# A change to a kernel

A Trainium2 kernel in raw Bass. Each change is traced through the code before it is run; then its result is given, and at the end why.

## The inputs

From the reference program:

~~~python
D_MODEL = 1024
BATCH = 1
SEQ = 512
DEPTH = 2
DEC_BATCH = 8
DEC_SEQ = 8
PAST_LEN = 2048
PAGE_SIZE = 128
D_MIX = D_MODEL
HEAD_DIM = 64
D_ATTN = D_MIX // 2
N_HEADS_A = D_ATTN // HEAD_DIM
ROPE_THETA = 500000.0
IDX_HEADS = 8
IDX_DIM = 64
TOPK_MAX = 256
Q_BLOCK = 128
D_POOL = D_MIX // 4
POOL_WINDOWS = (2, 4, 8, 16)
N_POOL_GROUPS = len(POOL_WINDOWS)
POOL_GROUP_DIM = D_POOL // N_POOL_GROUPS
POOL_STATE = max(POOL_WINDOWS) - 1
D_SGU = D_MIX - D_ATTN - D_POOL
SGU_HEADS = 4
SGU_HEAD_DIM = D_SGU // SGU_HEADS
CHUNK = 128
EPS = 1e-6
NEG_INF = -1e30
IN_SPLIT = (D_ATTN, D_ATTN, D_ATTN, IDX_HEADS * IDX_DIM, IDX_DIM, IDX_HEADS, D_ATTN,
            D_POOL, D_POOL, D_SGU, D_SGU, D_SGU)
IN_OFFSETS = tuple(int(o) for o in np.cumsum(IN_SPLIT)[:-1])
D_IN = int(sum(IN_SPLIT))
kernel_name = 'hybrid_dsa_pool_sgu_decode_step'
_drawn_inputs = setup_inputs
def setup_inputs(seed: int = 0) -> dict:
    key = jax.random.key(seed)
    ks = jax.random.split(key, 16)
    f32 = jnp.float32
    n_pages = PAST_LEN // PAGE_SIZE
    n_used = DEC_BATCH * n_pages
    n_pool = (n_used * 5) // 4
    page_table = jax.random.permutation(ks[0], n_pool)[:n_used].reshape(DEC_BATCH, n_pages).astype(jnp.int32)
    nrm = lambda k, s: jax.random.normal(k, s, f32)
    x_prompt = nrm(ks[1], (BATCH, SEQ, D_MODEL))
    x_sample = nrm(ks[2], (DEC_BATCH, DEC_SEQ, D_MODEL))
    cache_k = nrm(ks[3], (DEPTH, n_pool, PAGE_SIZE, N_HEADS_A, HEAD_DIM))
    cache_v = nrm(ks[4], (DEPTH, n_pool, PAGE_SIZE, N_HEADS_A, HEAD_DIM))
    cache_kidx = nrm(ks[5], (DEPTH, n_pool, PAGE_SIZE, IDX_DIM))
    state_pool = nrm(ks[6], (DEPTH, DEC_BATCH, POOL_STATE, D_POOL))
    norm_pre = 1.0 + 0.05 * nrm(ks[7], (DEPTH, D_MODEL))
    w_in = nrm(ks[8], (DEPTH, D_MODEL, D_IN)) * D_MODEL ** -0.5
    pool_w = nrm(ks[9], (DEPTH, N_POOL_GROUPS, POOL_GROUP_DIM, POOL_GROUP_DIM)) * POOL_GROUP_DIM ** -0.5
    pool_scale = 1.0 + 0.1 * nrm(ks[10], (DEPTH, D_POOL))
    sgu_w = nrm(ks[11], (DEPTH, SGU_HEADS, CHUNK, CHUNK)) * CHUNK ** -0.5
    sgu_b = 1.0 + 0.05 * nrm(ks[12], (DEPTH, SGU_HEADS, CHUNK))
    sgu_norm = 1.0 + 0.05 * nrm(ks[13], (DEPTH, D_SGU))
    w_out = nrm(ks[14], (DEPTH, D_MIX, D_MODEL)) * D_MIX ** -0.5
    norm_post = 1.0 + 0.05 * nrm(ks[15], (DEPTH, D_MODEL))
    return {'x_prompt': x_prompt, 'x_sample': x_sample, 'cache_k': cache_k, 'cache_v': cache_v,
            'cache_kidx': cache_kidx, 'state_pool': state_pool, 'page_table': page_table,
            'norm_pre': norm_pre, 'w_in': w_in, 'pool_w': pool_w, 'pool_scale': pool_scale,
            'sgu_w': sgu_w, 'sgu_b': sgu_b, 'sgu_norm': sgu_norm, 'w_out': w_out, 'norm_post': norm_post}
def setup_inputs(seed=0):
    import zlib
    import numpy as np
    out = dict(_drawn_inputs(seed))
    spreads = {}
    factors = {}
    for name, (base, spread) in spreads.items():
        noise = np.random.default_rng([zlib.crc32(name.encode()), seed]).standard_normal(out[name].shape)
        drawn = base * np.exp(spread * noise) if base else spread * noise
        out[name] = __import__('jax').numpy.asarray(drawn.astype(out[name].dtype))
    for name, factor in factors.items():
        out[name] = (out[name] * factor).astype(out[name].dtype)
    return out
~~~

## The kernel

This version passes the check below. Parts that the changes do not touch are left out, as marked.

~~~python
from contextlib import ExitStack
import numpy as np
import concourse.bass as bass
from concourse import mybir
F32 = mybir.dt.float32
I32 = mybir.dt.int32
ALU = mybir.AluOpType
ACT = mybir.ActivationFunctionType
AX_X = mybir.AxisListType.X
D = 1024
DEPTH = 2
SEQ = 512
NB, TQ = 8, 8
# ... lines 14 to 26 left out
NROW = SEQ + NS
PT_TILES = SEQ // P
ST = PT_TILES
# ... lines 30 to 33 left out
PAIRS = NB // 2
NCH = NPG // 4
RING = 8
BITS = 31
HW = NS // 2
KI0, KIW = 2048, 72
CHUNKS = (("qi", 1536, 512), ("q", 0, 512), ("k", 512, 512), ("v", 1024, 512),
          ("xg", 2632, 512), ("gc", 3656, 256), ("uv", 3144, 512), ("ga", 2120, 512))
CHUNK = {name: (i, c0, n) for i, (name, c0, n) in enumerate(CHUNKS)}
NW = len(CHUNKS) + 2
W_PIECES = {0: (("o", 4, 0), ("o", 4, 1), ("o", 4, 1)),
# ... lines 45 to 47 left out
            6: (("z", "gc", 0), ("z", "gc", 1), ("z", "gc", 1)),
            7: (("z", "uv", 4), ("z", "uv", 4), ("z", "uv", 0)),
            8: (("z", "ga", 0), ("z", "ga", 0), ("z", "ga", 1)),
            9: (("o", 1, 0), ("o", 1, 0), ("o", 2, 0))}
FIRST_TURNS = {("z", "qi", 0): 2}
# ... lines 53 to 58 left out
SEARCH_ROWS = (2 * ((_N // TQ) % PAIRS) + _N // HW) * TQ + _N % TQ
def _pack():
    parts = []
    def add(name, a):
# ... lines 63 to 67 left out
        parts.append(full)
# ... lines 69 to 72 left out
    for rt in range(PT_TILES):
# ... lines 74 to 81 left out
    for w in WINDOWS:
        inside = (s <= t) & (s > t - w)
        band.append(inside / w - (s == t))
        first = inside / np.minimum(w, t + 1) - (s == t)
        band0.append(first[:, :16])
        prev.append((((s - P) > t - w) / w)[:, :16])
        sb, sj = np.divmod(np.arange(NB * NSTATE), NSTATE)
        tb, tt = np.divmod(np.arange(NS), TQ)
        st_.append((sb[:, None] == tb[None]) & (sj[:, None] - NSTATE > tt[None] - w))
        st_[-1] = st_[-1] / w
        same = tb[:, None] == tb[None]
        new.append((same & (tt[:, None] <= tt[None]) & (tt[:, None] > tt[None] - w)) / w - np.eye(NS))
    add("band", np.stack(band, 1))
    add("band0", np.stack(band0, 1))
    add("prev", np.stack(prev, 1))
    add("pstate", np.stack(st_, 1))
    add("pnew", np.stack(new, 1))
    add("causal", np.where(t <= s, 0.0, -BIG))
    add("upper", (s <= t) * 1.0)
    r = np.arange(NS)
    b_, t_ = r // TQ, r % TQ
    new = np.where((b_[:, None] == b_[None]) & (t_[None] <= t_[:, None]), 0.0, -BIG)
    add("newmask", new[SEARCH_ROWS])
    pr = np.arange(P)
    add("ownhead", ((pr[:, None] // TQ) % (H // 2) == np.arange(H // 2)[None]) * 1.0)
    own_row = (pr[:, None] // NS == np.arange(16)[None] // TQ) & (pr[:, None] % TQ == np.arange(16)[None] % TQ)
    half = (pr // HW) % 2
    add("target", np.concatenate([own_row & (half == e)[:, None] for e in range(2)], 1) * 1.0)
    add("spread", (np.arange(P)[:, None] == t_[None]) * 1.0)
    add("block", (b_[:, None] == b_[None]) * 1.0)
    add("powers", np.tile(2.0 ** np.arange(BITS - 1, -1, -1)[None], (P, 1)))
    return np.concatenate(parts, 1)
CONSTS = _pack()
_ROW = np.arange(P)
SELECTORS = np.stack([SEARCH_ROWS[:, None] == 16 * p + ((_ROW // NS) * TQ + _ROW % TQ)[None]
                      for p in range(NB // 2)], 1).reshape(NS, -1).astype(np.float32)
SELECTORS = np.tile(SELECTORS, (2, 1))
BIT_TABLE = np.tile(np.append(1 << np.arange(BITS - 1, -1, -1), 0).astype(np.int32)[None], (P, 1))
HEADS = [(i, h) for i in range(PT_TILES) for h in range(H)]
SI = [(j, p) for j in range(NCH + 1) for p in range(PAIRS)]
MASK_PARTS = ((0, 1), (2, 3), (4,))
def _order():
    s = []
    def z(name, *tiles):
        s.extend(("z", name, rt) for rt in tiles)
    def rope(name, *tiles):
        s.extend(("rope", name, rt) for rt in tiles)
    def turned(name, *tiles):
        s.extend(("T", name, rt) for rt in tiles)
    def pi(i):
        s.extend(("pi", i, h) for h in range(H))
    def step(name, p, j):
        if name == "V":
            s.append(("turn", p, j))
        s.append((name, p, j))
    def pi(i):
        s.extend(("pi", i, h) for h in range(H))
    def masks(p, *parts):
        s.extend(("mask", p, n) for n in parts)
    def heads(m):
        if m < len(HEADS) // 2:
            s.extend(("qk", n) for n in (2 * m, 2 * m + 1))
            s.extend(("hexp", n) for n in (2 * m, 2 * m + 1))
    def weights(m):
        if m >= 0:
            s.extend(("pt", n) for n in (2 * m, 2 * m + 1))
    z("qi", ST)
    z("ki", ST)
    rope("qi", ST)
    rope("ki", ST)
    z("qi", 0)
    turned("qiT", ST)
    turned("kiT", ST)
    s.append(("x", 3))
    turned("whs", ST)
    s.append(("norm", 4))
    z("qi", 1)
# ... lines 159 to 246 stand in the diff
        7: ([("z", "ga", 1), ("gate", 0)], [("K", 3, 2), ("ln scale", ST), ("ln scale", 0), ("gaT", 0), ("yo", 1)]),
        8: ([("pool", ST)], [("pool w", ST), ("ln scale", 1), ("pool", 0), ("V", 2, 1), ("turn", 2, 2), ("pool w", 0)]),
        9: ([("z", "ga", 2)], [("K", 3, 3), ("pool", 1), ("gate", 1), ("yT", 0), ("pool w", 1), ("ln scale", 2)]),
        10: ([("o", 0)], [("V", 2, 2), ("turn", 2, 3), ("gaT", 1), ("ln scale", 3), ("snew", 3)]),
        11: ([("z", "ga", ST)], [("mask", 3, 0), ("pool", 2), ("mask", 3, 1), ("V", 2, 3), ("turn", 2, 4), ("pool w", 2),
# ... lines 252 to 258 stand in the diff
    for m in range(len(HEADS) // 2 + 1):
        heads(m)
        s += filler[m][0]
        weights(m - 1)
        s += filler[m][1]
        if m > 0:
            s.append(("pv", m - 1))
    s += [("V", 3, 3), ("turn", 3, 4), ("o", 3), ("V", 3, 4), ("od", 3), ("yo", 3), ("sT",), ("o", ST)]
    return s
ORDER = _order()
def _act_uses(step):
    kind = step[0]
    if kind in ("z", "pi", "snew"):
        return [step]
    if kind == "o":
        return [step + (0,)]
    if kind == "si":
        return [("si",) + SI[step[1]]]
    if kind == "K":
        return [("s",) + step[1:]]
    if kind == "turn":
        return [("pT",) + step[1:]]
    return []
def _dve_uses(step):
    kind = step[0]
    if kind == "T":
        return [step[1:]]
    if kind == "mask":
        return [("mk", step[1], n) for n in MASK_PARTS[step[2]]]
    if kind == "pool":
        return [("pl", step[1]), ("sg", step[1])]
    if kind == "pool w":
        return [("py", step[1])]
    if kind == "x":
        return [("x", RTO[step[1]], kh) for kh in range(2)]
    if kind == "sT":
        return [("gaTs",), ("yTs",)]
    if kind in ("yo", "qk", "pt", "gaT", "yT"):
        return [step]
    return []
ACT_USES = [u for step in ORDER for u in _act_uses(step)] + [("o", rt, 1) for rt in RTO]
DVE_USES = (
    [("x", rt, kh) for rt in RTO[:3] for kh in range(2)]
    + [u for step in ORDER for u in _dve_uses(step)]
)
ACT_NO = {u: n for n, u in enumerate(ACT_USES)}
DVE_NO = {u: n for n, u in enumerate(DVE_USES)}
NA, ND = len(ACT_USES), len(DVE_USES)
ACT_FULL = {u: sum(v[0] != "s" for v in ACT_USES[:n + 1]) for n, u in enumerate(ACT_USES)}
NF = max(ACT_FULL.values())
Z_STEPS = {name: [t[2] for t in ORDER if t[:2] == ("z", name)] for name in [c[0] for c in CHUNKS] + ["ki"]}
ROPED = {t[1:]: n + 1 for n, t in enumerate(t for t in ORDER if t[0] == "rope")}
NROPE = len(ROPED)
RELU = {t: n for n, t in enumerate(t for t in ORDER if t[0] in ("si", "pi", "turn"))}
PI = {t: n for n, t in enumerate(t for t in ORDER if t[0] == "pi")}
def _groups():
    out, first = [], {}
    for t in ORDER:
        if t[0] == "si":
            j, p = SI[t[1]]
            if j < NCH and p % 2 == 0:
                out.append(("ki", j, p))
            first[t] = len(out) - 1
        elif t[0] in ("K", "V") and t[2] < NCH:
            first[t] = len(out)
# ... lines 324 to 327 left out
LANDED = [16 * (8 if g[0] == "ki" else 2) for g in GROUPS]
# ... lines 329 to 331 left out
def build(nc, x_prompt, x_sample, k_pages_t, v_pages_n, kidx_t, state_pool, page_order, norm_pre_t, w_in, pool_w,
# ... lines 333 to 336 left out
    with ExitStack() as ctx:
# ... lines 338 to 341 left out
        bank = [ctx.enter_context(nc.psum_tensor(f"bank{i}", [P, 512], F32)) for i in range(4)]
# ... lines 343 to 364 left out
        V = vt[:, :].rearrange("p (t d) -> p t d", t=5)
# ... lines 366 to 394 left out
        gr = sb("gr", 5120)
        OB = [gr[:, 2560 + 512 * i:2560 + 512 * (i + 1)] for i in range(2)]
        GA = gr[:, 0:2560].rearrange("p (t d) -> p t d", t=5)
        YP = gr[:, 2560:3840].rearrange("p (t d) -> p t d", t=5)
        YS = gr[:, 3840:5120].rearrange("p (t d) -> p t d", t=5)
        small = sb("small", 1344)
        QC = small[:, 0:256].rearrange("p (c n) -> p c n", c=NC4)
        YOS = QC
        KNT = small[:, 256:512].rearrange("p (c n) -> p c n", c=NC4)
        QIB = small[:, 512:1024].rearrange("p (p2 b h q) -> p p2 b h q", p2=4, b=2, h=H)
        QIBf = small[:, 512:1024].rearrange("p (p2 n) -> p p2 n", p2=4)
        WHS = small[:, 1024:1280].rearrange("p (b n) -> p b n", b=NB)
        KINT = small[:, 1280:1344]
# ... lines 408 to 412 left out
        repb = sb("repb", PAIRS * P, mybir.dt.bfloat16)
        REP = repb[:, :].rearrange("p (a n) -> p a n", a=PAIRS)
# ... lines 415 to 425 left out
        bits = sb("bits", BITS + 1, I32)
# ... lines 427 to 466 left out
        init_done, pw_zeroed = sem("init_done"), sem("pool_w_zeroed")
# ... lines 468 to 470 left out
        roped = sem("roped")
        qi2_ready = sem("qi2_ready")
        wexp_ready = sem("wexp_ready")
        rs_pe, rs_dve = sem("relu_used_by_tensor"), sem("relu_used_by_vector")
# ... lines 475 to 517 left out
        def _(sp):
# ... lines 519 to 533 left out
            for l in range(DEPTH):
                for g, what in enumerate(GROUPS):
# ... lines 536 to 540 left out
                    if what[0] != "ki":
# ... lines 542 to 546 left out
                    if what[0] == "ki":
                        load_indexer_keys(sp, mybir.EngineType.SP, l, g, 0, group_in)
                    else:
                        cache = k_pages_t if what[0] == "K" else v_pages_n
# ... lines 551 to 563 left out
        def _(pool):
# ... lines 565 to 599 left out
            def load_small(l):
                if l > 0:
                    pool.wait_ge(dve_free, dve_no(l - 1, "yT", 3) + 1)
# ... lines 603 to 616 left out
            pool.dma_start(r2[:, 0:PAIRS * P], selectors).then_inc(const_in, 16)
# ... lines 618 to 623 left out
            for l in range(DEPTH):
# ... lines 625 to 627 left out
                store(kidx_prompt[l, 0], kidx_sample[l].rearrange("b t d -> (b t) d"), lambda rt: ZB[0:rows(rt), rt, 0:HD],
                      roped, lambda rt: l * NROPE + ROPED["ki", rt], st_ki)
# ... lines 630 to 634 left out
                store(v_prompt[l, 0].rearrange("s h d -> s (h d)"), v_sample[l].rearrange("b t h d -> (b t) (h d)"),
                      lambda rt: V[0:rows(rt), rt, :], act_free, lambda rt: act_no(l, "z", "v", rt) + 1, st_v)
# ... lines 637 to 648 left out
                pool.wait_ge(out_full, (l + 1) * PAIRS)
                pool.dma_start(GPOST, norm_post[l:l + 1, :].partition_broadcast(P)).then_inc(gpost_in, 16)
                if l + 1 < DEPTH:
                    pool.wait_ge(act_full, act_fulls(l, "z", "qi", 3))
# ... lines 653 to 655 left out
                    load_kw(l + 1)
                    for g in range(4):
                        load_odd_keys(l + 1, g)
                    load_small(l + 1)
                    load_w(l + 1, 1)
            pool.wait_ge(st_k, 16 * 5 * DEPTH)
            pool.wait_ge(st_v, 16 * 5 * DEPTH)
            pool.wait_ge(st_ki, 16 * 5 * DEPTH)
            pool.wait_ge(st_xb, 16 * 9 * DEPTH)
            pool.wait_ge(st_state, 16 * DEPTH)
            pool.wait_ge(st_cv, 16 * DEPTH)
            for i in range(5):
                pool.wait_ge(st_x[i], 16 * DEPTH)
        @block.scalar
        def _(act):
            def full(l, *u):
                act.wait_ge(act_full, act_fulls(l, *u))
                return act_banks[act_no(l, *u) % 2]
            def relu_buffer(l, t):
                n = RELU[t]
                if n < 2:
                    act.wait_ge(dve_full, dve_no(l, "qiT", ST) + 1)
                else:
                    t2 = [x for x in RELU if RELU[x] == n - 2][0]
                    if t2[0] == "si":
                        act.wait_ge(rs_pe, l * len(SI) + t2[1] + 1)
                    elif t2[0] == "pi":
                        act.wait_ge(rs_dve, l * len(PI) + PI[t2] + 1)
                    elif t2[2] < NCH:
                        act.wait_ge(group_used, l * NG + GROUP["V", t2[1], t2[2]] + 4)
                    else:
                        act.wait_ge(out_full, l * PAIRS + t2[1] + 1)
                return RS[n % 2]
            def evac_z(l, name, rt):
                m = rows(rt)
                b = full(l, "z", name, rt)
                if name == "ki":
                    nc.scalar.activation(ZB[0:m, rt, 0:HD], b[0:m, 0:HD], ACT.Copy)
                    nc.scalar.activation(WI[0:m, rt, :], b[0:m, HD:HD + H], ACT.Copy, scale=float(H) ** -0.5).then_inc(act_free, 1)
                elif rt == ST:
                    lo, hi = b[0:NS, :], b[NS:2 * NS, :]
                    if name == "xg":
                        nc.scalar.activation(ZA[0:m, rt, 0:DP], lo[:, 0:DP], ACT.Copy)
                        nc.scalar.activation(YP[0:m, rt, :], hi[:, 0:DP], ACT.Silu).then_inc(act_free, 1)
                    else:
                        w = CHUNK[name][2] // 2
                        dst = {"qi": ZA, "q": ZA, "k": ZB, "v": V, "uv": ZB, "gc": YS, "ga": GA}[name]
                        f = ACT.Silu if name in ("gc", "ga") else ACT.Copy
                        nc.scalar.activation(dst[0:m, rt, 0:w], lo[:, 0:w], f)
                        nc.scalar.activation(dst[0:m, rt, w:2 * w], hi[:, 0:w], f).then_inc(act_free, 1)
                elif name == "xg":
                    nc.scalar.activation(ZA[0:m, rt, 0:DP], b[0:m, 0:DP], ACT.Copy)
                    nc.scalar.activation(YP[0:m, rt, :], b[0:m, DP:2 * DP], ACT.Silu).then_inc(act_free, 1)
                elif name == "gc":
                    nc.scalar.activation(YS[0:m, rt, :], b[0:m, 0:DP], ACT.Silu).then_inc(act_free, 1)
                elif name == "ga":
                    nc.scalar.activation(GA[0:m, rt, :], b[0:m, :], ACT.Silu).then_inc(act_free, 1)
                else:
                    dst = {"qi": ZA, "q": ZA, "k": ZB, "v": V, "uv": ZB}[name]
                    nc.scalar.activation(dst[0:m, rt, :], b[0:m, :], ACT.Copy).then_inc(act_free, 1)
            def norm(l, i):
                rt = RTO[i]
                m = rows(rt)
                act.wait_ge(x_in[rt], 16 if l == 0 else 32)
                if l > 0:
                    act.wait_ge(x_new, (l - 1) * 5 + i + 1)
# ... lines 722 to 727 stand in the diff
                for s in ORDER:
                    if s[0] == "norm":
                        norm(l, s[1])
                    elif s[0] == "z":
                        name, rt = s[1:]
                        if name == "qi" and rt == ST and l > 0:
                            act.wait_ge(st_xb, 16 * 9 * l)
                        elif name == "ki" and rt == ST and l > 0:
                            act.wait_ge(dve_free, dve_no(l - 1, "yT", 3) + 1)
                        elif name == "q":
                            act.wait_ge(dve_full, dve_no(l, "qiT", rt) + 1)
                            if rt == ST:
                                act.wait_ge(qi2_ready, l + 1)
                        elif name == "k" and rt == ST:
                            act.wait_ge(st_ki, 16 * 5 * (l + 1))
                            act.wait_ge(st_cv, 16 * l)
                            act.wait_ge(dve_full, dve_no(l, "kiT", 0) + 1)
                        elif name == "v" and rt == ST and l > 0:
                            act.wait_ge(st_v, 16 * 5 * l)
                        elif name == "xg" and rt == ST:
                            act.wait_ge(dve_full, dve_no(l, "qT", 3) + 1)
                        elif name == "uv" and rt == ST:
                            act.wait_ge(st_k, 16 * 5 * (l + 1))
                            act.wait_ge(dve_full, dve_no(l, "kT", 3) + 1)
                        evac_z(l, name, rt)
                        if l == 0 and s == ("z", "ki", ST):
                            norm(0, 2)
                            norm(0, 3)
                    elif s[0] == "si":
                        j, p = SI[s[1]]
                        full(l, "si", j, p)
                        b = si_banks[s[1] % 2]
                        r = relu_buffer(l, s)
                        m, w = (P, 256) if j < NCH else (NS, NS)
                        nc.scalar.activation(r[0:m, 0:2 * w].rearrange("p (r n) -> p r n", r=2), b[0:m, :, 0:w], ACT.Relu)\
                            .then_inc(act_free, 1)
                    elif s[0] == "pi":
                        i, h = s[1:]
                        w = (i + 1) * P
                        b = full(l, "pi", i, h)
                        r = relu_buffer(l, s)
                        nc.scalar.activation(r[:, 0:w], b[:, 0:w], ACT.Relu).then_inc(act_free, 1)
                    elif s[0] == "K":
                        p, j = s[1:]
                        if l > 0 and j == 0 and p < 2:
                            act.wait_ge(x_new, l * 5)
                        act.wait_ge(group_used, l * NG + GROUP[s] + 4)
                        b = act_banks[act_no(l, "s", p, j) % 2]
                        nc.scalar.activation(SHC[p % 2][:, j * 512:(j + 1) * 512], b[:, :], ACT.Copy).then_inc(act_free, 1)
                    elif s[0] == "snew":
                        b = full(l, "snew", s[1])
                        nc.scalar.activation(SHN[s[1] % 2], b[:, 0:NS], ACT.Copy).then_inc(act_free, 1)
                    elif s[0] == "exp":
                        i = s[1] % 2
                        act.wait_ge(smax_ready, l * PAIRS + s[1] + 1)
                        nc.scalar.activation(SHC[i], SHC[i], ACT.Exp, bias=MXN[:, i:i + 1], scale=HD ** -0.5,
                                             accum_out=ESUM[:, 2 * i:2 * i + 1])
                        nc.scalar.activation(SHN[i], SHN[i], ACT.Exp, bias=MXN[:, i:i + 1], scale=HD ** -0.5,
                                             accum_out=ESUM[:, 2 * i + 1:2 * i + 2]).then_inc(exp_done, 1)
                    elif s[0] == "turn":
                        p, j = s[1:]
                        b = full(l, "pT", p, j)
                        r = relu_buffer(l, s)
                        m, w = (P, 512) if j < NCH else (NS, P)
                        nc.scalar.activation(r[0:m, 0:w], b[0:m, 0:w], ACT.Copy).then_inc(act_free, 1)
                    elif s[0] == "ln root":
                        act.wait_ge(ln_var, l + 1)
                        for rt in RTO:
                            m = rows(rt)
                            ins = nc.scalar.activation(RSTD[0:m, 5 + rt:6 + rt], VAR[0:m, 5 + rt:6 + rt], ACT.Sqrt)
                        ins.then_inc(ln_root, 1)
                    elif s[0] == "gaT":
                        i = s[1]
                        act.wait_ge(pvp_done, l * len(HEADS) // 2 + (i + 1) * H // 2)
                        act.wait_ge(dve_full, dve_no(l, "gaT", i) + 1)
# ... lines 803 to 824 left out
                for i, rt in enumerate(RTO):
# ... lines 826 to 838 left out
                    nc.scalar.activation(RSTD[0:m, 10:11], VAR[0:m, 10:11], ACT.Sqrt).then_inc(ostd_in, 1)
# ... lines 840 to 842 left out
        def _(dve):
# ... lines 844 to 856 left out
            def rope(view, m, heads, rt):
                rp = RP[ropes[0] % 2]
                if ropes[0] >= 2:
                    dve.wait_ge(roped, ropes[0] - 1)
                ropes[0] += 1
                z = view.rearrange("p (h d) -> p h d", h=heads)
                c = COS[0:m, rt:rt + 1, :].to_broadcast([m, heads, 16])
                r = rp[0:m, 0:heads * 16].rearrange("p (h d) -> p h d", h=heads)
                lo = SIN[0:m, rt:rt + 1, 0:8].to_broadcast([m, heads, 8])
                hi = SIN[0:m, rt:rt + 1, 8:16].to_broadcast([m, heads, 8])
                nc.vector.tensor_tensor(r[:, :, 0:8], z[:, :, 8:16], lo, ALU.mult)
                then(nc.vector.tensor_tensor(r[:, :, 8:16], z[:, :, 0:8], hi, ALU.mult))
                then(nc.vector.tensor_tensor(z[:, :, 0:16], z[:, :, 0:16], c, ALU.mult))
                return nc.vector.tensor_tensor(z[:, :, 0:16], z[:, :, 0:16], r, ALU.add)
# ... lines 871 to 937 left out
            def mask_and_max(l, p, part_no):
                i = p % 2
                if part_no == 0:
                    dve.wait_ge(act_free, act_no(l, "snew", p) + 1)
# ... lines 942 to 951 left out
                if part_no == 2:
# ... lines 953 to 955 left out
                    dve.wait_ge(smax_ready, l * PAIRS + p + 1)
            def own_heads(l, p):
                i = p % 2
                dve.wait_ge(exp_done, l * PAIRS + p + 1)
# ... lines 960 to 962 left out
                dve.wait_ge(out_full, l * PAIRS + p + 1)
# ... lines 964 to 967 left out
            def sample_out(l, p):
                b = full(l, "yo", p)
# ... lines 970 to 990 left out
            def copy_turned(l, name, rt):
                b = full(l, name, rt)
                four = b[:, :].rearrange("p (c n) -> p c n", c=4)
                if name == "qiT" and rt == ST:
# ... lines 995 to 999 left out
                elif name == "kiT":
# ... lines 1001 to 1011 left out
                elif rt == ST:
                    ins = nc.vector.tensor_copy(QC if name == "qT" else KNT, b[:, 0:256].rearrange("p (c n) -> p c n", c=NC4))
                else:
                    ins = nc.vector.tensor_copy({"qiT": QIT, "qT": QT, "kT": KT}[name][:, :, rt * P:(rt + 1) * P], four)
                ins.then_inc(dve_free, 1)
            def rope_step(l, name, rt):
                m = rows(rt)
                dve.wait_ge(act_free, act_no(l, "z", name, rt) + 1)
                if name == "ki":
                    rope(ZB[0:m, rt, 0:HD], m, 1, rt).then_inc(roped, 1)
# ... lines 1022 to 1024 left out
                else:
                    rope((ZB if name == "k" else ZA)[0:m, rt, :], m, H, rt).then_inc(roped, 1)
                if rt == ST and name == "qi":
# ... lines 1028 to 1032 left out
                if rt == ST and name == "ki":
# ... lines 1034 to 1055 left out
            def gate_heads(l, i):
                b = full(l, "gaT", i)
# ... lines 1058 to 1087 left out
            nc.vector.memset(small[:, 512:1024], 0.0).then_inc(init_done, 1)
            dve.wait_ge(init_done, 1)
# ... lines 1090 to 1094 left out
            then(nc.vector.tensor_copy(repb[:, :], r2[:, 0:PAIRS * P]))
# ... lines 1096 to 1098 left out
            for l in range(DEPTH):
                for s in ORDER:
# ... lines 1101 to 1104 left out
                    elif s[0] == "rope":
                        rope_step(l, s[1], s[2])
                        if l == 0 and s == ("rope", "qi", ST):
                            norm(0, 2)
                        elif l == 0 and s == ("rope", "ki", ST):
# ... lines 1110 to 1113 left out
                    elif s[0] == "queries":
                        dve.wait_ge(dve_free, dve_no(l, "qT", ST) + 1)
# ... lines 1116 to 1124 left out
                    elif s[0] == "sc":
                        j = s[1]
                        dve.wait_ge(rs_pe, l * len(SI) + PAIRS * (j + 1))
# ... lines 1128 to 1135 left out
                    elif s[0] == "sel":
# ... lines 1137 to 1144 left out
                    elif s[0] == "pi":
# ... lines 1146 to 1149 left out
                        dve.wait_ge(act_free, act_no(l, "pi", i, h) + 1)
# ... lines 1151 to 1163 left out
                    elif s[0] == "psel":
# ... lines 1165 to 1167 left out
                    elif s[0] == "ptake":
# ... lines 1169 to 1173 left out
                    elif s[0] == "od":
                        own_heads(l, s[1])
                    elif s[0] == "yo":
                        sample_out(l, s[1])
                    elif s[0] == "ln":
                        rt = s[1]
                        m = rows(rt)
                        dve.wait_ge(act_free, act_no(l, "z", "uv", rt) + 1)
# ... lines 1182 to 1205 left out
                    elif s[0] == "gaT":
                        gate_heads(l, s[1])
                    elif s[0] == "yT":
                        i = s[1]
                        b = full(l, "yT", i)
                        nc.vector.tensor_copy(HT[:, NC4:KC, i * P:(i + 1) * P], b[:, :].rearrange("p (c n) -> p c n", c=4))\
                            .then_inc(dve_free, 1)
                    elif s[0] == "sT":
                        dve.wait_ge(dve_free, dve_no(l, "yo", PAIRS - 1) + 1)
# ... lines 1215 to 1225 left out
                    dve.wait_ge(osq_done, l * 10 + 5 + i + 1)
                    then(nc.vector.tensor_tensor(VAR[0:m, 11:12], SS[0:m, 10 + i:11 + i], SS[0:m, 15:16], ALU.add))
                    nc.vector.tensor_scalar(VAR[0:m, 10:11], VAR[0:m, 11:12], 1.0 / D, EPS, ALU.mult, ALU.add).then_inc(ovar_ready, 1)
                    rstd_of(m, 10, ostd_in, l * 5 + i + 1)
                    o = OB[i % 2][0:m, :]
                    nc.vector.scalar_tensor_tensor(o, o, RSTD[0:m, 10:11], GPOST[0:m, 512:D], ALU.mult, ALU.mult)
                    dve.wait_ge(x_in[rt], 16 * (l + 2))
                    x = X[0:m, rt, 0:512]
                    then(nc.vector.scalar_tensor_tensor(x, ZA[0:m, rt, :], RSTD[0:m, 10:11], x, ALU.mult, ALU.add))
                    x = X[0:m, rt, 512:D]
                    ins = nc.vector.tensor_tensor(x, x, o, ALU.add)
                    ins.then_inc(x_new, 1)
                    if l + 1 < DEPTH and i > 0:
                        if i == 1:
                            dve.wait_ge(gpre_in, 16 * (l + 2))
                        norm(l + 1, i - 1)
                        if i >= 2:
                            copy_ht(l + 1, RTO[i - 2])
        @block.tensor
        def _(pe):
            def act_bank(l, *u):
                n = act_no(l, *u)
                if n >= 2:
                    pe.wait_ge(act_free, n - 1)
                return act_banks[n % 2]
            def dve_bank(l, *u):
                n = dve_no(l, *u)
                if n >= 2:
                    pe.wait_ge(dve_free, n - 1)
                return dve_banks[n % 2]
            def chunk_in(n):
                if n > 0:
                    pe.wait_ge(w_in_s[n % 2], 64 * ((n + 1) // 2))
            def sample_product(b, weights, w, parts=None):
                for k in range(KC):
                    if parts and k % 2 == 0:
                        pe.wait_ge(parts[k // 2], 16)
                    for t in range(2):
                        mm = pe.matmul(b[t * NS:(t + 1) * NS, 0:w // 2], HT[:, k, SEQ:SEQ + NS],
                                       weights[:, k, t * (w // 2):(t + 1) * (w // 2)],
                                       start=(k == 0), stop=(k == KC - 1), skip_group_check=True)
                return mm
            def project_tile(l, name, rt):
                m = rows(rt)
                first = rt == Z_STEPS[name][0]
                if name == "ki":
                    if first:
                        pe.wait_ge(kw_in, 16 * 3 * (l + 1))
                    weights, w = KW, KIW
                else:
                    ci, _, w = CHUNK[name]
                    n = l * NW + ci
                    if first:
                        chunk_in(n)
                    weights = [W[n % 2][:, k, 0:w] for k in range(KC)]
                b = act_bank(l, "z", name, rt)
                if name == "qi":
                    pe.wait_ge(dve_free, dve_no(l, "x", rt, 1) + 1)
                if rt == ST and name != "ki":
                    sample_product(b, W[n % 2], w, w_first if n == 0 else None).then_inc(act_full, 1)
                else:
                    for k in range(KC):
                        mm = pe.matmul(b[0:m, 0:w], HT[:, k, rt * P:rt * P + m], weights[k],
                                       start=(k == 0), stop=(k == KC - 1))
                    mm.then_inc(act_full, 1)
# ... lines 1291 to 1297 stand in the diff
                    t = pe.transpose(b[:, c * m:(c + 1) * m], z[0:m, rt, c * P:(c + 1) * P], IDENT[0:m, 0:m])
                t.then_inc(dve_full, 1)
            def turned(l, name, rt):
                if name == "qiT" and rt == ST:
                    b = dve_bank(l, "qiT", rt)
                    pe.wait_ge(qi2_ready, l + 1)
                    for h in range(H):
                        t = pe.transpose(b[:, h * NS:(h + 1) * NS], QI2[:, h * P:(h + 1) * P], IDENT[0:NS, 0:NS])
                    t.then_inc(dve_full, 1)
                elif name == "kiT":
                    b = dve_bank(l, "kiT", rt)
                    if rt == ST:
                        pe.wait_ge(kid_ready, l * 5 + 1)
                        t = pe.transpose(b[:, 0:NS], ZB[0:NS, ST, 128:256], IDENT[0:NS, 0:NS])
                    else:
                        pe.wait_ge(kid_ready, (l + 1) * 5)
                        for i in range(PT_TILES):
                            t = pe.transpose(b[:, i * P:(i + 1) * P], ZB[:, i, 128:256], IDENT)
                    t.then_inc(dve_full, 1)
                elif name == "whs":
                    b = dve_bank(l, "whs", rt)
                    pe.wait_ge(wexp_ready, l + 1)
                    for e in range(NB):
                        t = pe.transpose(b[:, e * NS:(e + 1) * NS], WEXP[:, e * P:(e + 1) * P], IDENT[0:NS, 0:NS])
                    t.then_inc(dve_full, 1)
                elif name == "sgus":
                    b = dve_bank(l, "sgus", rt)
                    pe.wait_ge(wt_ready, l + 1)
                    pe.wait_ge(const_in, 48)
                    pe.matmul(b[0:NS, 0:32], SPREAD, WT[:, :, 0:TQ], start=True, stop=True)
                    pe.matmul(b[0:NS, 32:36], SPREAD, sbt[:, 0:4], start=True, stop=True).then_inc(dve_full, 1)
                else:
                    kind = {"qiT": "qi", "qT": "q", "kT": "k"}[name]
                    transpose_tile(l, name, ZB if name == "kT" else ZA, rt, l * NROPE + ROPED[kind, rt])
            def group(l, g):
                pe.wait_ge(group_in[g % 4], l * ALL_IN[g % 4] + ARRIVED[g])
                return 2 * (g % 4)
            def sample_scores(l, s):
                j, p = SI[s[1]]
                if s[1] == 0:
                    pe.wait_ge(dve_free, dve_no(l, "whs", ST) + 1)
                    if l > 0:
                        pe.wait_ge(pvp_free, l * PT_TILES)
                        pe.wait_ge(od_ready, l * PAIRS)
                if j == NCH:
                    keys = KINT
                elif p % 2 == 0:
                    keys = PG[group(l, GROUP[s])]
                else:
                    g = GROUP[s]
                    pe.wait_ge(odd_in[g % 4], 128 * (2 * l + g // 4 + 1))
                    keys = PG[2 * (g % 4) + 1]
                if act_no(l, "si", j, p) >= 2:
                    pe.wait_ge(act_free, act_no(l, "si", j, p) - 1)
                b = si_banks[s[1] % 2]
                w = 256 if j < NCH else NS
                for r, c in ((0, 0), (1, 1), (0, 1), (1, 0))[:4 if j < NCH else 1] + (((1, 0),) if j == NCH else ()):
                    batch, half = slice(r * HD, (r + 1) * HD), slice(c * NS, (c + 1) * NS)
                    mm = pe.matmul(b[half, r, 0:w], QIBf[batch, p, r * NS:(r + 1) * NS], keys[batch, c * w:(c + 1) * w],
                                   start=True, stop=True, tile_position=(r * HD, c * NS), skip_group_check=True)
                mm.then_inc(act_full, 1)
            def sum_heads(l, n):
                j, p = SI[n]
                w = 256 if j < NCH else NS
                rl = RS[RELU["si", n] % 2]
# ... lines 1363 to 1367 left out
                for r, c in ((0, 0), (1, 1), (0, 1), (1, 0))[:4 if j < NCH else 1] + (((1, 0),) if j == NCH else ()):
                    half, row = slice(c * NS, (c + 1) * NS), c * NS + r * HW
                    mm = pe.matmul(dve_banks[(j + c) % 2][row:row + HW, 0:w], WHS[half, 2 * p + r, :], rl[half, r * w:(r + 1) * w],
                                   start=(p == 0), stop=(p == PAIRS - 1), tile_position=(c * NS, row), skip_group_check=True)
# ... lines 1372 to 1374 left out
            def k_step(l, s):
# ... lines 1376 to 1379 left out
                for u in range(2):
                    two = []
                    for par in range(2):
                        s0 = group(l, GROUP[s] + 2 * u + par)
                        two.append(pg[:, s0 * DA:(s0 + 2) * DA].rearrange("p (e c n) -> p e c n", e=2, c=NC4))
# ... lines 1385 to 1393 left out
            def new_keys(l, p):
                if p == 0:
                    pe.wait_ge(dve_free, dve_no(l, "kT", ST) + 1)
                bk = act_bank(l, "snew", p)
# ... lines 1398 to 1418 left out
            def turn_weights(l, p, j):
                if j == 0:
                    pe.wait_ge(exp_done, l * PAIRS + p + 1)
# ... lines 1422 to 1429 left out
            def v_step(l, s):
                p, j = s[1:]
                r = RS[RELU["turn", p, j] % 2]
                pe.wait_ge(act_free, act_no(l, "pT", p, j) + 1)
                if j == 0 and l * PAIRS + p >= 2:
                    pe.wait_ge(od_ready, l * PAIRS + p - 1)
# ... lines 1436 to 1450 left out
                else:
                    if p == 0:
                        pe.wait_ge(act_free, act_no(l, "z", "v", ST) + 1)
                    for par in range(2):
                        for g in range(2):
                            r0 = par * NS + g * HW
                            mm = pe.matmul(acc[r0:r0 + HW, 0:DP], r[0:NS, r0:r0 + HW],
                                           V[0:NS, ST, g * DP:(g + 1) * DP], start=False, stop=True,
                                           tile_position=(0, r0), skip_group_check=True)
                    mm.then_inc(out_full, 1)
            def turn_out(l, p):
                bk = dve_bank(l, "yo", p)
                pe.wait_ge(od_ready, l * PAIRS + p + 1)
# ... lines 1464 to 1505 left out
            def prompt_values(l, m):
# ... lines 1507 to 1511 left out
                for kb in range(i + 1):
                    for e in range(2):
                        mm = pe.matmul(pvp_banks[i % 2][e * HD:(e + 1) * HD, c0:c0 + P], V[:, kb, (h + e) * HD:(h + e + 1) * HD],
# ... lines 1515 to 1527 left out
            def output_tile(l, rt, j):
# ... lines 1529 to 1532 left out
                if j == 0:
                    pe.wait_ge(dve_free, (dve_no(l, "yTs") if rt == ST else max(dve_no(l, "gaT", rt), dve_no(l, "yT", rt))) + 1)
# ... lines 1535 to 1543 left out
            pe.wait_ge(init_done, 1)
            turn_x(0, 0)
            turn_x(0, 1)
            for l in range(DEPTH):
                for s in ORDER:
# ... lines 1549 to 1554 left out
                    elif s[0] == "T":
                        turned(l, s[1], s[2])
# ... lines 1557 to 1560 left out
                    elif s[0] == "pi":
                        i, h = s[1:]
                        w = (i + 1) * P
                        if PI[s] == 0:
                            pe.wait_ge(dve_free, max(dve_no(l, "kiT", 0), dve_no(l, "qiT", 3)) + 1)
                        b = act_bank(l, "pi", i, h)
# ... lines 1567 to 1569 left out
                    elif s[0] == "K":
                        k_step(l, s)
                    elif s[0] == "snew":
# ... lines 1573 to 1575 left out
                    elif s[0] == "turn":
                        turn_weights(l, s[1], s[2])
                    elif s[0] == "V":
                        v_step(l, s)
                    elif s[0] == "yo":
# ... lines 1581 to 1599 left out
                    elif s[0] == "gaT":
                        i = s[1]
                        b = dve_bank(l, "gaT", i)
# ... lines 1603 to 1606 left out
                    elif s[0] == "yT":
                        i = s[1]
                        b = dve_bank(l, "yT", i)
# ... lines 1610 to 1633 left out
def kernel(**inputs):
# ... lines 1635 to 1647 left out
    laid["page_table"] = laid["page_table"].reshape(PAIRS, 2, NCH, 2, 2).transpose(0, 2, 3, 1, 4).reshape(1, NB * NPG)
# ... lines 1649 to 1653 left out
    for name, a in arrays.items():
        args.append(nc.dram_tensor(name, a.shape, _mybir.dt.from_np(a.dtype), kind="ExternalInput").ap())
    for i, shape in enumerate(_OUTS):
        args.append(nc.dram_tensor(f"out_{i}_dram", shape, F32, kind="ExternalOutput").ap())
    args.append(nc.dram_tensor("x_mid", [NROW, D], F32, kind="Internal").ap())
# ... lines 1659 to 1661 left out
~~~

## The check

Each version is built for the chip and then run in the instruction-level simulator with its race detector on. The run must end, and the outputs must be finite and agree with the reference within bounds. A version can fail by a data race, a semaphore race, a deadlock, NaN or inf, wrong values, a read of memory that it has not written, or a refusal by the build. The simulator fills memory that was never written with NaN and refuses most reads of bytes that still belong to an earlier tile.

## Change 1, to the kernel above

~~~diff
--- before.py
+++ after.py
@@ -159,88 +159,96 @@
     s.append(("x", 4))
     rope("qi", 0, 1)
     for n in range(len(SI) + 1):
-        if n == 2 * PAIRS:
-            z("qi", 2)
+        if n in (4, 8):
+            z("qi", 1 + n // 4)
+        if n in (8, 12):
+            rope("qi", n // 4)
         if n < len(SI):
             s.append(("si", n))
         if n > 0:
             s.append(("hs", n - 1))
             if n % PAIRS == 0:
                 s.append(("sc", n // PAIRS - 1))
-    s.append(("sel", 0, 5))
+    s.append(("sel", 0, 2))
     z("q", ST)
-    z("qi", 3)
+    turned("qiT", 0, 1)
     z("ki", 0, 1, 2, 3)
-    rope("qi", 2)
     rope("q", ST)
-    rope("qi", 3)
+    turned("qiT", 2, 3)
+    rope("ki", 0, 1, 2, 3)
+    z("q", 0)
     turned("qT", ST)
     s.append(("queries",))
-    turned("qiT", 0, 1, 2, 3)
+    turned("kiT", 0)
+    s.append(("sel", 2, 29))
+    z("q", 1)
     s.append(("K", 0, 0))
-    rope("ki", 0, 1, 2, 3)
-    z("q", 0)
-    turned("kiT", 0)
-    s.append(("sel", 5, 29))
+    z("q", 2)
     s.append(("K", 0, 1))
-    z("q", 1, 2)
-    s.append(("K", 0, 2))
     z("q", 3)
     z("k", ST)
+    s.append(("K", 0, 2))
+    z("k", 0)
     s.append(("K", 0, 3))
-    z("k", 0)
+    z("k", 1)
     s.append(("K", 1, 0))
-    z("k", 1, 2)
+    z("k", 2)
     s.append(("K", 1, 1))
     rope("k", ST)
     s.append(("sel", 29, BITS))
     z("k", 3)
+    z("v", ST)
     turned("kT", ST)
     s += [("take",), ("snew", 0), ("K", 1, 2)]
-    z("v", ST, 0)
-    masks(0, 0, 1, 2)
-    s += [("exp", 0), ("K", 1, 3), ("snew", 1)]
+    z("v", 0)
+    masks(0, 0)
+    s.append(("K", 1, 3))
+    masks(0, 1)
+    s.append(("snew", 1))
+    masks(0, 2)
     pi(1)
+    s.append(("exp", 0))
+    pi(2)
     s.append(("turn", 0, 0))
-    masks(1, 0, 1, 2)
-    s += [("exp", 1), ("V", 0, 0)]
-    pi(2)
-    s.append(("turn", 0, 1))
+    masks(1, 0)
+    s.append(("V", 0, 0))
+    masks(1, 1, 2)
+    s.append(("exp", 1))
+    pi(3)
+    s += [("turn", 0, 1), ("psel", 0, 4)]
+    rope("q", 0)
     z("v", 1)
-    rope("q", 0)
-    s.append(("V", 0, 1))
-    pi(3)
-    s += [("turn", 0, 2), ("psel", 0, 3)]
+    s += [("V", 0, 1), ("turn", 0, 2)]
     rope("q", 1)
     z("v", 2)
     turned("qT", 0)
-    s += [("V", 0, 2), ("turn", 0, 3), ("psel", 3, 5)]
+    s += [("V", 0, 2), ("turn", 0, 3), ("psel", 4, 7)]
     rope("q", 2, 3)
     turned("qT", 1)
     z("v", 3)
-    s += [("V", 0, 3), ("turn", 0, 4), ("psel", 5, 9)]
+    s += [("V", 0, 3), ("turn", 0, 4), ("psel", 7, 12)]
     turned("qT", 2, 3)
     z("xg", ST, 0)
     rope("k", 0)
-    s += [("V", 0, 4), ("K", 2, 0), ("turn", 1, 0), ("od", 0), ("psel", 9, 12)]
+    s += [("V", 0, 4), ("K", 2, 0), ("turn", 1, 0), ("od", 0), ("psel", 12, 15)]
     rope("k", 1)
     z("xg", 1)
     turned("sgus", ST)
     turned("kT", 0)
-    s += [("V", 1, 0), ("turn", 1, 1), ("psel", 12, 14)]
+    s += [("V", 1, 0), ("turn", 1, 1), ("psel", 15, 18)]
     rope("k", 2, 3)
     z("xg", 2)
     z("gc", ST)
     turned("kT", 1)
-    s += [("K", 2, 1), ("psel", 14, 17)]
+    s += [("K", 2, 1), ("psel", 18, 21)]
     z("xg", 3)
     turned("kT", 2, 3)
-    s += [("V", 1, 1), ("turn", 1, 2), ("psel", 17, 20)]
+    s += [("V", 1, 1), ("turn", 1, 2), ("psel", 21, 25)]
     filler = {
-        0: ([("z", "gc", 0), ("z", "gc", 1), ("K", 2, 2), ("psel", 20, 24)], []),
-        1: ([("z", "gc", 2), ("z", "gc", 3)], [("V", 1, 2), ("turn", 1, 3), ("psel", 24, 28)]),
-        2: ([("z", "uv", ST)], [("z", "uv", 0), ("K", 2, 3), ("psel", 28, BITS), ("ptake", 0)]),
-        3: ([("snew", 2), ("yo", 0)], [("z", "uv", 1), ("V", 1, 3), ("turn", 1, 4), ("ptake", 1), ("ptake", 2)]),
+        0: ([("z", "gc", 0), ("z", "gc", 1), ("K", 2, 2), ("psel", 25, 28)], []),
+        1: ([("z", "gc", 2), ("z", "gc", 3)], [("V", 1, 2), ("turn", 1, 3), ("psel", 28, BITS)]),
+        2: ([("z", "uv", ST)], [("z", "uv", 0), ("K", 2, 3), ("ptake", 0), ("ptake", 1)]),
+        3: ([("snew", 2), ("yo", 0)], [("z", "uv", 1), ("V", 1, 3), ("turn", 1, 4), ("ptake", 2)]),
         4: ([("z", "uv", 2), ("V", 1, 4)], [("mask", 2, 0), ("K", 3, 0), ("mask", 2, 1), ("od", 1), ("mask", 2, 2), ("exp", 2)]),
         5: ([("z", "uv", 3)], [("K", 3, 1), ("turn", 2, 0)]),
         6: ([("z", "ga", 0)], [("V", 2, 0), ("turn", 2, 1)] + [("ln", rt) for rt in RTO] + [("ln root",)]),
@@ -252,7 +260,7 @@
                                  ("mask", 3, 2), ("exp", 3)]),
         12: ([("V", 2, 4), ("pool", 3)], [("turn", 3, 0), ("z", "ga", 3), ("yT", 1), ("pool w", 3), ("V", 3, 0), ("od", 2)]),
         13: ([("turn", 3, 1), ("yT", 2)], [("o", 1), ("gate", 2), ("V", 3, 1)]),
-        14: ([("turn", 3, 2), ("gaT", 2)], [("yo", 2), ("yT", 3)]),
+        14: ([("turn", 3, 2)], [("gaT", 2), ("yo", 2), ("yT", 3)]),
         15: ([("V", 3, 2)], [("turn", 3, 3)]),
         16: ([], [("gate", 3), ("o", 2), ("gaT", 3)]),
     }
@@ -722,6 +730,8 @@
                 nc.scalar.activation(gr[0:m, 3584:4608], X[0:m, rt, :], ACT.Square, accum_out=SS[0:m, rt:rt + 1]).then_inc(sq_done, 1)
                 act.wait_ge(var_ready, l * 5 + i + 1)
                 nc.scalar.activation(RSTD[0:m, rt:rt + 1], VAR[0:m, rt:rt + 1], ACT.Sqrt).then_inc(rstd_in, 1)
+            act.wait_ge(init_done, 1)
+            nc.scalar.activation(gr[:, 0:1], small[:, 512:513], ACT.Sqrt)
             for i in range(2):
                 norm(0, i)
             for l in range(DEPTH):
@@ -1291,7 +1301,7 @@
             def transpose_tile(l, name, z, rt, value):
                 m = rows(rt)
                 b = dve_bank(l, name, rt)
-                if name == "qT" and rt == ST:
+                if name == "qiT" and rt == 0:
                     pe.wait_ge(sc_ready, (l + 1) * (NCH + 1))
                 pe.wait_ge(roped, value)
                 for c in range(NC4):
~~~

### Trace

1. Hunks in order.
 - Indexer loop: `z("qi", 2)` goes from n=8 to n=4 and `z("qi", 3)` into n=8; `rope("qi", 2)` and `rope("qi", 3)` enter at n=8 and n=12. Touches ZA, act banks, `roped`.
 - After the loop: `qiT` 0..3 move ahead of `qT` ST and `queries`; the first `sel` ends at 2; `z("q")`, `z("k")` and `z("v", ST)` shift among the K steps. Touches dve banks, QIT, V.
 - Masks, pi, exp and turn are interleaved anew; `psel` ranges are re-cut. Touches RS, SHC, SHN, dve banks.
 - `filler`: psel and ptake move; `gaT` 2 moves behind `weights(13)`.
 - ScalarE: a new Sqrt reads `small[:, 512:513]` and writes `gr[:, 0:1]`, after `init_done`.
 - TensorE: the `sc_ready` wait moves from `qT` ST to `qiT` 0.

2. Loop by hand. SI has 5·4 = 20 entries.
 - n=4 emits z qi 2, si 4, hs 3, sc 0. n=8 emits z qi 3, rope qi 2, si 8, hs 7, sc 1. n=12 emits rope qi 3, si 12, hs 11, sc 2. n=20 emits hs 19, sc 4.
 - Does a projection lack its input? `pe.wait_ge(dve_free, dve_no(l, "x", rt, 1) + 1)` covers it, and ("x", 4) stands before the loop, so VectorE serves it first.
 - Rope qi 2 waits `act_free` of z qi 2, evacuated before si 4. Rope qi 3 waits for the evacuation at n=8. No cycle.

3. Do the si banks survive an interposed z? `si_banks[s[1] % 2]` alternates by si number, while the wait is `act_no - 1`, so every use up to act_no−2 is evacuated. Si n−2 is never later than that index, with or without a z between. A z bank goes by n%2, whose last owner is at n−2 or earlier. Both hold.

4. PSUM of the head sums. `sum_heads` writes `dve_banks[(j + c) % 2]`, outside DVE_USES, so `dve_bank`'s own wait does not protect those banks.
 - The old first T after the loop was `qT` ST; the new first is `qiT` 0.
 - `if name == "qiT" and rt == 0:` followed by `pe.wait_ge(sc_ready, (l + 1) * (NCH + 1))` gives 5 for layer 0 and 10 for layer 1, all five sc reads.
 - `qiT` 0 does reach `transpose_tile`: only `qiT` ST has its own branch in `turned`.
 - `qiT` 1 and `qT` ST come later in TensorE's stream, behind that wait. No T, x or mask stands inside the loop. The move matches the reorder.

5. Rope counts. ROPED is recomputed from ORDER: qi ST 1, ki ST 2, qi 0 and 1 are 3 and 4, qi 2 is 5, qi 3 is 6, q ST 7, ki 0..3 are 8..11. VectorE walks the same list, so value and completion agree. T `qiT` 2 waits l·NROPE+5; the ki store waits through the same table. RP reuse waits on `ropes[0] - 1`.

6. Overwriting ZA: can z q rt land before qi is transposed? `act.wait_ge(dve_full, dve_no(l, "qiT", rt) + 1)` answers for each tile. TensorE's order is z q ST, qiT 0 and 1, z ki, qiT 2 and 3, z q 0, so the awaited transposes are already issued. Z q ST waits for qiT ST and `qi2_ready`, both early.

7. ZB: z k ST waits for `st_ki` and `kiT` 0. Rope ki 0..3 comes before T kiT 0, which comes before z k ST, so the store's `roped` values are reached. Z k 0..3 follow on ScalarE. The pool's steps before that store are left out.

8. Weight slots. Within each of the chunks qi, q, k, v and xg the tile order is still ST, 0, 1, 2, 3, and the chunk order is still qi, q, k, v, xg. Z k starts after z q 3; z v ST starts after q has left slot 1. Part of `W_PIECES` is left out.

9. `queries` waits for `qT` ST. Its place before K 0 0 stays. `sel` covers 0..2, 2..29, 29..31 without a gap; its body is left out, so a hidden meaning of 5 cannot be excluded.
 `psel`: 0-4, 4-7, 7-12, 12-15, 15-18, 18-21, 21-25, 25-28, 28-31. Complete, after pi(3), and ptake 0..2 are done before heads(4), the first of tile 1.

10. K and V order: K 0 0..3, K 1 0..3, V 0 0.., unchanged relative to each other, so GROUPS and its four slots are the same.

11. RELU ring.
 - The sequence is pi(1), pi(2), turn 0 0, pi(3), turn 0 1. Pi(3,0) reuses the buffer of pi(2,7): `rs_dve`. Pi(3,1) reuses turn 0 0's: `group_used` of V 0 0, which stands before pi(3).
 - Turn 0 2 follows pi(3,7); turn 0 3 needs V 0 1, issued earlier. Turn 1 1 needs `out_full` of V 0 4, also earlier.
 Every consumer precedes the waiter in ORDER.

12. Masks and exp.
 - Mask 0 parts follow snew 0 and K 0 3. K 1 3 between them writes SHC[1], the other buffer. Snew 1 writes SHN[1].
 - Exp 0 waits `smax_ready`, raised by mask 0 part 2, ahead of pi(1). Turn 0 0 waits `exp_done`; ScalarE reaches exp after pi(1), whose TensorE work precedes the turn.
 - Masks for p=1 follow snew 1; exp 1 follows them, and turn 1 0 is far later. No circular wait.

13. `gaT` 2 at m=14: ScalarE needs pvp_done 12 (layer 0), while pv 0..12 were issued by the end of m=13. O 2 and gaT 3 come at m=16. Pv of tile 3 uses `pvp_banks[1]`, released by gaT 1 at m=10. Fine.

14. New ScalarE Sqrt. `small[:, 512:513]` is zeroed by `memset(small[:, 512:1024], 0.0).then_inc(init_done, 1)`, and the wait precedes the read; Sqrt of 0 is finite.
 - VectorE later writes QIB there. That needs qiT ST, which needs rope qi ST, which waits for z qi ST's `act_free`, a later ScalarE instruction. The Trainium skill's PSUM page calls ScalarE's queue strict FIFO, so the read precedes.
 - The output, column 0 of `gr`, lies outside the norm scratch 3584:4608. GA is later rewritten by ScalarE itself.
 SBUF fp32 operands are ordinary for the instruction.

15. Memory used earlier than before: QIT before the end of `sel`, and V[ST] before `take`. Z v ST keeps `st_v` for layer 1. Whether those tensors share bytes with search scratch is in left-out lines; no printed line shows such sharing.

16. Weighing. No printed place fails. The riskiest access is the transposes of qiT into banks just used by the head sums, closed by the moved `sc_ready` wait. What remains is aliasing and waits in unseen lines. The forecast is that the version passes.

Verdict before the run: it passes the check (chance of passing: 82 in 100).

### Result

The version passed the check. It also gave the right result on a Trainium2 chip.

## Why change 1 passed

A near version failed with a data race:

~~~text
PsumBankConflict: PSUM bank conflict (core 0): PE WRITE(bank3) and the earlier DVE READ(bank3) both use PSUM bank 3, partitions 0-31, and nothing orders them: the earlier instruction is DVE instruction #72 and engine PE is only synchronized with DVE instructions through #71.
Prior Instruction I-8081 : DVE TensorCopy wait:S[relu_used_by_tensor]>=16 out=[dt.float32@r1_set+1920:[[5120, 64], [1, 256]]] in=[dt.float32@bank3_set:[[512, 64], [1, 256]]] 
[cut]
~~~

From that version to this one:

~~~diff
--- before.py
+++ after.py
@@ -194,8 +194,8 @@
     s.append(("K", 1, 0))
     z("k", 2)
+    s.append(("K", 1, 1))
     rope("k", ST)
     s.append(("sel", 29, BITS))
     z("k", 3)
-    s.append(("K", 1, 1))
     z("v", ST)
     turned("kT", ST)
@@ -1302,5 +1302,5 @@
                 m = rows(rt)
                 b = dve_bank(l, name, rt)
-                if name == "qT" and rt == ST:
+                if name == "qiT" and rt == 0:
                     pe.wait_ge(sc_ready, (l + 1) * (NCH + 1))
                 pe.wait_ge(roped, value)
~~~

Moving `turned("qiT", 0, 1)` ahead of `turned("qT", ST)` was the easiest place to break it. `sum_heads` writes `dve_banks[(j + c) % 2]` outside `DVE_USES`, so `dve_bank`'s `dve_free` wait does not count the sc reads of those banks. The deciding rule, from the code: the first transpose after the indexer loop must wait `sc_ready`, unless another of its waits already covers the sc reads. Here that is `if name == "qiT" and rt == 0:` with `(l + 1) * (NCH + 1)`, so 5, then 10. The kernel before kept the wait on `qT` ST, then the first transpose.

The near version left the wait on `qT` ST while `qiT` 0 ran earlier. Its message shows a VectorE copy of bank3 that waits for `relu_used_by_tensor` 16 = PAIRS·(3+1): sc 3 of layer 0. With j=4 the head sums use only c=0, hence `dve_banks[0]`; `dve_banks[1]` keeps sc 3 as its last reader. `qiT` 0 is number 13 in `DVE_USES`, odd, so it takes `dve_banks[1]`. The unordered TensorE write is therefore likely `qiT` 0's transpose; the message does not name it. The Trainium skill's PSUM page says that two engines on one bank and quadrant at once collide with an error. The near version on a chip: not run.

The trace in hindsight. The forecast was right, and step 4 decided it: the head sums bypass `dve_bank`, and the moved wait guards the new first transpose. No conclusion is false here, but step 15 overstates one point: `QIT` was already written before the end of `sel` in the kernel before, between `("sel", 0, 5)` and `("sel", 5, 29)`; it now only comes after 2 bits instead of 5. Step 3 rested on left-out lines: `si_banks` and `act_banks` are not printed, and its closing about a z bank needs them not to share banks. With si 0 as act use 4, z qi 2 is 8 and si 4 is 9, both even-indexed in their own lists, while si 4 waits only for uses through 7. Steps 7, 8, 9 and 15 also lean on unseen lines (pool steps, `W_PIECES`, the `sel` body, aliasing). The pass settles these doubts for the simulator run; the chip run adds only a right result.

To carry over. When a reorder changes which transpose first reuses PSUM banks that another step writes outside the bank counter, check that the explicit wait for that step's readers moves to the new first user.
